# A change to a kernel

A Trainium2 kernel in raw Bass. Each change is traced through the code before it is run; then its result is given, and at the end why.

## The inputs

From the reference program:

~~~python
D_MODEL = 1024
BATCH = 1
SEQ = 256
DEPTH = 2
DEC_BATCH = 8
DEC_SEQ = 8
PAST_LEN = 256
PAGE_SIZE = 128
N_RET_LAYERS = DEPTH // 2
N_MOBA_LAYERS = DEPTH - N_RET_LAYERS
RET_HEADS = 4
RET_DK = D_MODEL // RET_HEADS
RET_DV = 2 * RET_DK
RET_VW = RET_HEADS * RET_DV
RET_CHUNK = 128
ROPE_BASE = 10000.0
MOBA_HEADS = 8
MOBA_HD = D_MODEL // MOBA_HEADS
MOBA_W = MOBA_HEADS * MOBA_HD
MOBA_BLOCK = 256
MOBA_TOPK = 3
MOBA_Q_BLOCK = 64
REL_BUCKETS = 32
REL_MAX_DIST = 128
EPS = 1e-6
kernel_name = "yoco_retention_moba_step"
_drawn_inputs = setup_inputs
def setup_inputs(seed: int = 0) -> dict:
    key = jax.random.key(seed)
    ks = jax.random.split(key, 20)
    n_pages = PAST_LEN // PAGE_SIZE
    n_used = DEC_BATCH * n_pages
    n_phys = n_used + n_used // 4
    def nrm(k, shape, scale):
        return jax.random.normal(k, shape, jnp.float32) * scale
    def gain(k, shape):
        return 1.0 + 0.02 * jax.random.normal(k, shape, jnp.float32)
    ret_in_w = 2 * RET_HEADS * RET_DK + 2 * RET_VW
    return {
        "x_prompt": nrm(ks[0], (BATCH, SEQ, D_MODEL), 1.0),
        "x_sample": nrm(ks[1], (DEC_BATCH, DEC_SEQ, D_MODEL), 1.0),
        "state_ret": nrm(ks[2], (N_RET_LAYERS, DEC_BATCH, RET_HEADS, RET_DK, RET_DV), RET_DK ** -0.5),
        "cache_k": nrm(ks[3], (n_phys, PAGE_SIZE, MOBA_HEADS, MOBA_HD), 1.0),
        "cache_v": nrm(ks[4], (n_phys, PAGE_SIZE, MOBA_HEADS, MOBA_HD), 1.0),
        "page_table": jax.random.permutation(ks[5], n_phys)[:n_used].reshape(DEC_BATCH, n_pages).astype(jnp.int32),
        "ret_norm_w": gain(ks[6], (N_RET_LAYERS, D_MODEL)),
        "ret_w_in": nrm(ks[7], (N_RET_LAYERS, D_MODEL, ret_in_w), D_MODEL ** -0.5),
        "ret_gn_w": gain(ks[8], (N_RET_LAYERS, RET_HEADS, RET_DV)),
        "ret_w_out": nrm(ks[9], (N_RET_LAYERS, RET_VW, D_MODEL), RET_VW ** -0.5),
        "kv_norm_w": gain(ks[10], (D_MODEL,)),
        "w_kv": nrm(ks[11], (D_MODEL, 2 * MOBA_W), D_MODEL ** -0.5),
        "k_norm_w": gain(ks[12], (MOBA_HD,)),
        "moba_norm_w": gain(ks[13], (N_MOBA_LAYERS, D_MODEL)),
        "moba_w_in": nrm(ks[14], (N_MOBA_LAYERS, D_MODEL, 2 * MOBA_W), D_MODEL ** -0.5),
        "q_norm_w": gain(ks[15], (N_MOBA_LAYERS, MOBA_HD)),
        "moba_w_out": nrm(ks[16], (N_MOBA_LAYERS, MOBA_W, D_MODEL), MOBA_W ** -0.5),
        "rel_bias": nrm(ks[17], (REL_BUCKETS, MOBA_HEADS), 0.5),
    }
def setup_inputs(seed=0):
    import zlib
    import numpy as np
    out = dict(_drawn_inputs(seed))
    spreads = {}
    factors = {'ret_gn_w': 5.472,
     'kv_norm_w': 2.907,
     'k_norm_w': 3.073,
     'moba_norm_w': 8.0,
     'q_norm_w': 8.0}
    for name, (base, spread) in spreads.items():
        noise = np.random.default_rng([zlib.crc32(name.encode()), seed]).standard_normal(out[name].shape)
        drawn = base * np.exp(spread * noise) if base else spread * noise
        out[name] = __import__('jax').numpy.asarray(drawn.astype(out[name].dtype))
    for name, factor in factors.items():
        out[name] = (out[name] * factor).astype(out[name].dtype)
    return out
~~~

## The kernel

This version passes the check below. Parts that the changes do not touch are left out, as marked.

~~~python
import math
from contextlib import ExitStack
import numpy as np
import concourse.bass as bass
from concourse import mybir
F32 = mybir.dt.float32
F32R = mybir.dt.float32r
I32 = mybir.dt.int32
ALU = mybir.AluOpType
ACT = mybir.ActivationFunctionType
AX = mybir.AxisListType
P = 128
D = 1024
KT = D // P
TP, TS = 256, 64
T = TP + TS
NSEQ, NEW = 8, 8
RH, DK, DV = 4, 256, 512
MH, HD = 8, 128
PAST, PAGE = 256, 128
NPG = PAST // PAGE
EPS = 1e-6
MASKED = -1e30
BUCKETS, MAX_DIST = 32, 128
CW = 2048
RAW = 3
NST = 8
NCP = 4
FAR = PAST + NEW - 1
LINE = 392
TOK = [(0, P), (P, P), (TP, TS)]
PAIRED = ("rv", "mk", "mv", "mo")
TILES = {"rq": 2, "rk": 2, "rv": 3, "rg": 2, "ro": 2, "mq": 2, "mk": 3, "mv": 3, "mg": 2, "mo": 3}
LOG_DECAY = [math.log1p(-(2.0 ** (-5 - h))) for h in range(RH)]
C_COS, C_SIN = 0, T
C_DS = 2 * T
C_QD = C_DS + RH * TS
C_KDP = C_QD + RH * TS
C_KDS = C_KDP + 2 * RH
C_SEL = C_KDS + RH
C_SB = C_SEL + TS
C_DT = C_SB
C_N = C_DT + RH * TP
def shape_constants():
    half = DK // 2
    inv = np.float32(10000.0) ** (-np.arange(half, dtype=np.float32) / half)
    pos = np.concatenate([np.arange(TP), PAST + np.tile(np.arange(NEW), NSEQ)]).astype(np.float32)
    ang = (pos[None, :] * inv[:, None].astype(np.float32)).astype(np.float32).astype(np.float64)
    lg = np.array(LOG_DECAY)
    scale = DK ** -0.5
# ... lines 51 to 77 left out
def kp_banks(n):
    return (6, 7) if n % 2 else (3, 4)
def sb_bank(pair):
    return (6, 3, 5, 5)[pair]
def tile_order(kind, a, b):
    return (2, 0, 1) if (kind, a, b) == ("mo", 1, 1) else tuple(range(TILES[kind]))
def make_schedule():
    chunks, steps, use, used = [], [], {}, [0] * 8
    def fill(bank, *key):
        use[(*key, bank)] = used[bank]
        used[bank] += 1
# ... lines 89 to 145 left out
    def states(h):
        return [[("XC", h, 0)], [("UP", h, 0)], [("UP", h, 1)], [("XC", h, 1)], [("UP", h, 2)], [("UP", h, 3)],
                [("FX", h), ("GNA", h), ("SG", h)], [("US", h)], [("SS", h)], [("SR", h), ("SM", h)]]
    for kt in range(KT):
# ... lines 150 to 160 left out
    def halves(g):
        return [(g[2 * n], g[2 * n + 1]) for n in range(len(g) // 2)]
    g = [[] for _ in range(32)]
    for at, step in ((0, ("XC", 3, 0)), (1, ("SH", 2)), (2, ("XC", 3, 1)), (4, ("FX", 3)), (4, ("GNA", 3)), (5, ("SG", 3)),
                     (6, ("SS", 3)), (8, ("SR", 3)), (9, ("SM", 3)), (11, ("SH", 3)), (13, ("UP", 3, 0)), (16, ("UP", 3, 1)),
                     (19, ("UP", 3, 2)), (22, ("UP", 3, 3)), (24, ("US", 3))):
# ... lines 167 to 180 left out
    for kt in range(KT + 1):
# ... lines 182 to 233 left out
def build(nc, a):
# ... lines 235 to 237 left out
    with ctx:
        def sb(name, shape, dt=F32, stack=ctx):
            return stack.enter_context(nc.sbuf_tensor(name, shape, dt))
        def sem(name):
            return ctx.enter_context(nc.semaphore(name))
# ... lines 243 to 245 left out
        xT = sb("xT", [P, KT, T])
        xn_hi = sb("xn_hi", [P, KT, T + TS], F32R)
        xn_lo = sb("xn_lo", [P, KT, T], F32R)
        ym_hi = sb("ym_hi", [P, KT, T], F32R)
        ym_lo = sb("ym_lo", [P, KT, T], F32R)
        scr = sb("scr", [P, KT, T])
        eye = sb("eye", [P, 2 * P + 4])
        ident, ones, own = eye[:, 0:P], eye[:, P:2 * P], eye[:, 2 * P:2 * P + 4]
        wcols = sb("wcols", [P, 48])
        eps = sb("eps", [P, 2])
        rsb = sb("rsb", [P, T])
        rms = sb("rms", [P, 4])
        pages = sb("pages", [1, NSEQ * NPG], I32)
        W_RET, W_KV, W_MOBA, W_GN, W_Q = 0, 8, 16, 24, 40
        ret = ExitStack()
        def rb(name, shape, dt=F32):
            return sb(name, shape, dt, ret)
        st = rb("st", [P, NST, 2 * DV])
# ... lines 264 to 266 left out
        raw_qk = rb("raw_qk", [P, 2, 2, T])
# ... lines 268 to 281 left out
        gs = rb("gs", [P, 4, T])
# ... lines 283 to 294 left out
        def mb(name, shape, dt=F32):
            return sb(name, shape, dt, moba)
# ... lines 297 to 326 left out
        bank = [ctx.enter_context(nc.psum_tensor(f"bank{i}", [P, 512], F32)) for i in range(8)]
        v_rows = nc.dram_tensor("v_rows", (NSEQ, 4, NEW, DV), F32, kind="Internal").ap()
        k_rows = nc.dram_tensor("k_rows", (NSEQ, 4, NEW, DK), F32, kind="Internal").ap()
        one_line = nc.dram_tensor("bias_line", (MH, LINE), F32, kind="Internal").ap()
        scratch = nc.dram_tensor("bias_lines", (P, MH, LINE), F32, kind="Internal").ap()
        x_loaded = [sem(f"x_loaded{t}") for t in range(3)]
        eye_loaded, wrow_loaded, cst_loaded = sem("eye_loaded"), sem("wrow_loaded"), sem("cst_loaded")
        roots_done, diag_done, wcols_done = sem("roots_done"), sem("diag_done"), sem("wcols_done")
        first_w_loaded, silu_done = sem("first_w_loaded"), sem("silu_done")
# ... lines 336 to 342 left out
        x_hi_done, x_lo_done = sem("x_hi_done"), sem("x_lo_done")
# ... lines 344 to 355 left out
        act_steps, dve_steps, pool_steps = sem("act_steps"), sem("dve_steps"), sem("pool_steps")
# ... lines 357 to 374 left out
            def __init__(self, eng, s):
                self.eng, self.s, self.n = eng, s, 0
            def __call__(self, ins):
                ins.then_inc(self.s, 1)
                self.n += 1
            def wait(self):
                self.eng.wait_ge(self.s, self.n)
        def await_free(pe, b, *key):
            if use[(*key, b)]:
                pe.wait_ge(bank_read[b], use[(*key, b)])
        def await_full(eng, b, *key):
            eng.wait_ge(bank_full[b], use[(*key, b)] + 1)
        def await_read(eng, b, *key):
            eng.wait_ge(bank_read[b], use[(*key, b)] + 1)
        def await_lo(eng, c, n):
            if c == 0 and n >= 2:
                eng.wait_ge(first_lo_done, n - 1)
            else:
                eng.wait_ge(w_lo_done, 4 * c + n + 1 - (2 if c else 0))
        def await_ks(eng, n):
            if n < 0:
                return
            if n % 8 == 7:
                await_full(eng, 5, "PS", n // 8)
            else:
                eng.wait_ge(ks_done, n + 1 - (n + 1) // 8)
        def window(n, bb):
            return wide[:, n, 24 * bb:24 * bb + 32]
        def x_pieces(c):
            return KT // 2 if chunks[c][0] in PAIRED else KT
        hi_parts = [s for s in steps if s[0] in ("YA", "PG")]
        lo_parts = [s for s in steps if s[0] in ("YB", "PG")]
        def y_hi(*step):
            return 3 * KT + hi_parts.index(step) + 1
        def y_lo(*step):
            return 3 * KT + lo_parts.index(step) + 1
        def await_ret_over(eng):
            for s in range(RH * NSEQ - NST, RH * NSEQ):
                eng.wait_ge(st_stored[s % NST], 16 * (s // NST + 1))
            eng.wait_ge(fin_stored, 16 * RH)
            eng.wait_ge(y_lo_done, RH)
        def qz_at(d):
            flat = qz[:, 256 * d:256 * d + 272].rearrange("p (g x) -> p g x", x=136)
            return flat[:, :, 0:P].rearrange("p g (j m) -> p g j m", m=32)[:, :, :, 0:NEW]
        def y_now(h):
            return raw_qk.ap().rearrange("p a e t -> p (a e) t") if h == 2 else scr[:, 0:4, :]
        def y_parts(h):
            k0 = 4 * (h % 2)
            hi, lo = (ym_hi, ym_lo) if h < 2 else (xn_hi, xn_lo)
            return hi[:, k0:k0 + 4, 0:T], lo[:, k0:k0 + 4, :]
        def up_bank(b, d):
            return (6, 7, 3, 4)[2 * (b % 2) + d]
        def tile_use(kind, i):
            c = [k for k, x in enumerate(chunks) if x[0] == kind and (kind not in PAIRED or x[2])][i // TILES[kind]]
            return next((s[3], *s[:3]) for s in steps if s[:3] == ("TILE", c, i % TILES[kind]))
        def await_chunk_used(eng, c):
            if chunks[c][0] in PAIRED and chunks[c][2] == 0:
                eng.wait_ge(pair_half, sum(x[0] in PAIRED and x[2] == 0 for x in chunks[0:c + 1]))
            else:
                await_full(eng, *next((s[3], *s[:3]) for s in steps if s[:3] == ("TILE", c, TILES[chunks[c][0]] - 1)))
# ... lines 435 to 448 left out
        def chunk_view(buf, c, s):
            return buf[:, s, :].rearrange("p (k n) -> p k n", k=x_pieces(c))
# ... lines 451 to 453 left out
        def out_rows(name):
            p, s = a[f"{name}_prompt"], a[f"{name}_sample"]
            if name != "y":
                p, s = p.rearrange("b t h d -> b t (h d)"), s.rearrange("b t h d -> b t (h d)")
            return [p[0, 0:P], p[0, P:TP], s.rearrange("b t d -> (b t) d")]
# ... lines 459 to 461 left out
        def _(sp):
            n_stored = [0]
            skew = MH * LINE - 1
            def store(dst, src):
                sp.dma_start(dst, src).then_inc(stored, 16)
                n_stored[0] += 16
            def load_chunk(c):
                if c >= nchunks:
                    return
                if c >= RAW:
                    await_lo(sp, c - RAW, 1)
                    await_lo(sp, c - RAW, 3)
                to, src = chunk_view(w_raw, c, c % RAW), chunk_source(c)
                if c == 0:
                    sp.dma_start(to[:, 0:KT // 2], src[:, 0:KT // 2]).then_inc(first_w_loaded, 16)
                    to, src = to[:, KT // 2:KT], src[:, KT // 2:KT]
                sp.dma_start(to, src).then_inc(w_loaded[c % RAW], 16)
            def load_state(s):
                if s >= RH * NSEQ:
                    return
                if s >= NST:
                    sp.wait_ge(st_stored[s % NST], 16 * (s // NST))
                elif s < 3:
                    await_full(sp, KT - 1, "X", KT - 1)
                    sp.wait_ge(roots_done, 2)
                sp.dma_start(st[:, s % NST, :].rearrange("p (k e) -> p k e", k=2),
                             st_dram[s % NSEQ, s // NSEQ]).then_inc(st_loaded[s % NST], 16)
            def store_state(s):
                for d in range(2):
                    await_read(sp, up_bank(s, d), "UP", s // NSEQ, s % NSEQ // 2)
                sp.dma_start(st_out[s % NSEQ, s // NSEQ],
                             st[:, s % NST, :].rearrange("p (k e) -> p k e", k=2)).then_inc(st_stored[s % NST], 16)
            def load_pair(pair):
                load_state(2 * pair)
                load_state(2 * pair + 1)
            def store_pair(pair):
                store_state(2 * pair)
                store_state(2 * pair + 1)
            def load_page(n):
                m, vals = n % 16, n >= 16
                if n >= 16 + NCP:
                    sp.wait_ge(pv_done, n - 15 - NCP)
                elif n >= NCP:
                    await_full(sp, kp_banks(n - NCP)[1], "KP", n - NCP)
                page = sp.value_load(pages[0:1, m:m + 1], min_val=0, max_val=a["cache_k"].shape[0] - 1)
                src = a["cache_v"] if vals else a["cache_k"]
                sp.dma_start(cache[:, n % NCP, :], src[bass.ds(page, 1)].rearrange("o p h d -> p (o h d)"))\
                    .then_inc(cache_loaded[n % NCP], 16)
            for t, (c0, m) in enumerate(TOK):
                sp.dma_start(st[0:m, t, :], x_rows[t]).then_inc(x_loaded[t], 16)
                if t == 0:
                    sp.dma_start(eye[:, :], a["c_eye"]).then_inc(eye_loaded, 16)
            sp.wait_ge(x_loaded[0], 16)
            load_chunk(0)
            load_chunk(1)
            sp.dma_start(cst[:, :], a["c_ret"][:, 0:C_SB]).then_inc(cst_loaded, 16)
            sp.dma_start(dt[:, :], a["c_ret"][:, C_DT:C_DT + TP]).then_inc(dt_loaded, 16)
            sp.dma_start(hot[:, :], a["c_hot"]).then_inc(table_loaded, 16)
            sp.dma_start(relb[:, :], a["rel_bias"]).then_inc(table_loaded, 16)
            for step in steps:
                kind = step[0]
                if kind == "CHUNK":
                    c = step[1]
                    load_chunk(c + 2)
                    if c == 3:
                        await_read(sp, 6, "BT")
                        sp.dma_start(one_line, line[:, :]).then_inc(line_stored, 16)
                        sp.dma_start(pages[:, :], a["page_table"].rearrange("b n -> (b n)").rearrange("(o n) -> o n", o=1))\
# ... lines 530 to 540 left out
                elif kind == "KT":
# ... lines 542 to 545 left out
                    for term, src in enumerate((vs_hi, vs_lo, vs_hi, vs_lo)):
                        sp.dma_start(v_rows[:, term], src[:, :].bitcast(F32)).then_inc(v_rows_stored, 16)
                    if h:
                        load_pair(4 * h + 3)
                elif kind == "SC":
# ... lines 551 to 554 left out
                    for term, src in enumerate((ks_hi, ks_hi, ks_lo, ks_lo)):
                        sp.dma_start(k_rows[:, term], src[:, :].bitcast(F32)).then_inc(k_rows_stored, 16)
                    sp.wait_ge(v_rows_stored, 64 * (h + 1))
                    if h:
# ... lines 559 to 608 left out
                elif kind == "KX" and step[1] % 2 == 0:
                    p = step[1] // 2
                    for t, (c0, m) in enumerate(TOK):
                        await_read(sp, *tile_use("mk", 3 * p + t))
                        sp.dma_start(k_out[t][:, 512 * p:512 * p + 512], rows[0:m, t, :]).then_inc(rows_stored, 16)
                elif kind == "SN":
# ... lines 615 to 617 left out
                elif kind == "YA" and step[1] == 0:
                    for t in range(3):
                        await_read(sp, *tile_use("mv", 3 + t))
                    for t, (c0, m) in enumerate(TOK):
                        store(v_out[t], mvp[:, t, :] if t < 2 else mvs[0:TS, :])
                elif kind == "TILE" and chunks[step[1]][0] == "mo":
                    p, t = chunks[step[1]][1], step[2]
                    await_read(sp, *tile_use("mo", 3 * p + t))
                    sp.dma_start(y_out[t][:, 512 * p:512 * p + 512], rows[0:TOK[t][1], t, :]).then_inc(rows_stored, 16)
            for s in range(RH * NSEQ - NST, RH * NSEQ):
                sp.wait_ge(st_stored[s % NST], 16 * (s // NST + 1))
            sp.wait_ge(fin_stored, 16 * RH)
            sp.wait_ge(rows_stored, 4 * 48)
            sp.wait_ge(stored, n_stored[0])
        @block.tensor
        def _(pe):
            def close(mm, b):
                mm.then_inc(bank_full[b], 1)
            def project(step):
                c, i, b, k0, k1 = step[1:]
                kind, h, part = chunks[c]
                paired = kind in PAIRED
                base = KT // 2 * part if paired else 0
                whole = c + 1 if paired and part == 0 else c
                tiles = [(i, b)]
                if c == 0:
                    if i == 1:
                        return
                    tiles = [(0, b), (1, tile_use("rq", 1)[0])]
                    await_free(pe, *tile_use("rq", 1))
                if base + k0 == 0:
                    await_free(pe, b, "TILE", whole, i)
                hi, lo = chunk_view(w_hi, c, c % 2), chunk_view(w_lo, c, c % 2)
                x_hi, x_lo = xn_hi[:, :, 0:T], xn_lo
                if kind in ("mq", "mg") or (kind, h) == ("ro", 0):
                    x_hi, x_lo = ym_hi, ym_lo
                first = {"rq": 8, "mq": 16, "mk": 24}.get(kind) if h == 0 and i == 0 else None
                stacked = paired and i == 2
                if stacked and h == 0 and k0 == 0:
                    pe.wait_ge(stack_done, {"rv": 1, "mk": 2, "mv": 2, "mo": 3 + part}[kind])
                for wk in range(k0, k1):
                    k = base + wk
                    if i == tile_order(*chunks[c])[0] and paired:
                        await_lo(pe, c, wk)
                    elif i == 0 and not paired and k % 2 == 0:
                        await_lo(pe, c, k // 2)
# ... lines 664 to 670 left out
                    if first:
                        pe.wait_ge(x_lo_done, first - 8 + k + 1)
                    if kind == "mo" and h == 0 and i == 0:
                        pe.wait_ge(x_lo_done, y_lo("YB", k))
                    for n, (w, x) in enumerate(((hi, x_hi), (hi, x_lo), (lo, x_hi))):
                        flags = {"start": k == 0 and n == 0, "stop": k == KT - 1 and n == 2 and kind != "mo"}
# ... lines 677 to 696 left out
            for step in steps:
                kind = step[0]
                if kind == "X":
                    pe.wait_ge(eps_done, 1)
                    for n in range(5):
                        pe.matmul(bank[7][:, 0:TP], qz[:, 0:P], qz[:, 0:TP], start=True, stop=True)
                    pe.wait_ge(eye_loaded, 16)
                    for t, (c0, m) in enumerate(TOK):
                        pe.wait_ge(x_loaded[t], 16)
                        for kt in range(KT):
                            mm = pe.transpose(bank[kt][:, c0:c0 + m], st[0:m, t, P * kt:P * kt + P], ident[0:m, 0:m])
                            if t == 2 and kt == 3:
                                pe.wait_ge(wrow_loaded, 16 * 5)
                                mm = pe.transpose(bank[3][:, 384:425], wrow[:, :], ident[0:41, 0:41])
                            if t == 2 and kt < KT - 1:
                                close(mm, kt)
                    for n in range(12):
                        mm = pe.matmul(bank[7][:, 384:512], qz[:, 0:P], qz[:, 0:P], start=True, stop=True)
                    close(mm, 7)
                elif kind == "RP":
                    pe.wait_ge(diag_done, 1)
                    await_free(pe, 3, *step)
                    for t, (c0, m) in enumerate(TOK):
                        mm = pe.matmul(bank[3][:, c0:c0 + m], ones[0:m, :], diag[0:m, t, 0:m], start=True, stop=True)
                    close(mm, 3)
                elif kind == "NS":
                    kt = step[1]
                    if kt == 1:
                        await_free(pe, 5, "NORM", 1)
                    if kt < KT - 2:
                        pe.wait_ge(pair_sum_done, kt // 2 + 1)
                    else:
                        pe.wait_ge(sq_done, RH + kt + 1)
                    mm = pe.matmul(bank[5][:, 0:T], ones, scr[:, kt, :], start=kt == 1, stop=kt == KT - 1)
                    if kt == KT - 1:
# ... lines 732 to 753 left out
                elif kind == "OP":
                    h = step[1]
                    await_read(pe, 5, "SC", h)
                    for i in range(3 * h, 3 * h + 3):
                        await_read(pe, *tile_use("rv", i))
                    for e in range(4):
                        b = 6 + e // 2
# ... lines 761 to 947 left out
        def _(act):
            done = Steps(act, act_steps)
            def lower_half(dst, b):
                act.activation(dst, bank[b][TS:P, :], ACT.Copy).then_inc(half_done, 1)
            def split_hi(c, n):
                if c >= nchunks:
                    return
                if c == 0 and n == 0:
                    act.wait_ge(first_w_loaded, 16)
                elif n == (2 if c == 0 else 0):
                    act.wait_ge(w_loaded[c % RAW], 16 * (c // RAW + 1))
                    if c >= 2:
                        await_chunk_used(act, c - 2)
                part = slice(CW // 4 * n, CW // 4 * (n + 1))
                act.activation(w_hi[:, c % 2, part], w_raw[:, c % RAW, part], ACT.Copy).then_inc(w_hi_done, 1)
            for r0, name, n in ((W_RET, "ret_norm_w", 8), (W_KV, "kv_norm_w", 8), (W_MOBA, "moba_norm_w", 8),
                                (W_GN, "ret_gn_w", 16), (W_Q, "q_norm_w", 1)):
# ... lines 965 to 970 left out
            for step in steps:
# ... lines 972 to 981 left out
                elif kind == "W":
                    kt = step[1]
                    await_read(act, *tile_use("ro", KT + kt))
                    if kt == 0:
                        await_full(act, *tile_use("ro", KT - 1))
                    act.activation(ym_hi[:, kt, :], xT[:, kt, :], ACT.Copy, scale=wcols[:, W_MOBA + kt:W_MOBA + kt + 1])\
                        .then_inc(x_hi_done, 1)
                elif kind == "SQ":
                    kt = step[1]
                    await_read(act, *tile_use("ro", KT + kt))
                    if kt == 0:
                        act.wait_ge(y_lo_done, RH)
                    act.activation(scr[:, kt, :], xT[:, kt, :], ACT.Square).then_inc(sq_done, 1)
                elif kind == "RMS":
                    await_full(act, 5, "NORM", 1)
                    act.activation(rsb[:, :], bank[5][:, 0:T], ACT.Sqrt, bias=eps[:, 0:1], scale=1.0 / D)\
                        .then_inc(bank_read[5], 1)
                elif kind == "NB":
# ... lines 1000 to 1002 left out
                    if kt == 0:
                        await_full(act, *tile_use("ro", 2 * KT - 1))
                    act.wait_ge(unsplit_done, kt + 1)
                    act.activation(xn_hi[:, kt, 0:T], scr[:, kt, :], ACT.Copy).then_inc(x_hi_done, 1)
                elif kind == "ST":
                    n = step[1]
                    act.wait_ge(x_lo_done, (8, 24, y_lo("PG", 0), y_lo("PG", 1))[n])
                    if n:
                        await_full(act, *tile_use(*(("rv", 11), ("mv", 5), ("mv", 5))[n - 1]))
                    ks_at = slice(0, KT) if n < 2 else slice(4 * n - 8, 4 * n - 4)
                    act.activation(xn_hi[:, ks_at, T:T + TS], xn_lo[:, ks_at, TP:T].bitcast(F32), ACT.Copy).then_inc(stack_done, 1)
                elif kind == "ME":
                    head = step[1]
                    await_read(act, *tile_use("mq", head))
                    if head >= 2:
                        act.wait_ge(qs_done, head - 1)
                    act.activation(sqp[:, head % 2, :], ps[:, head % 2, 0:TP], ACT.Square)
                    act.activation(sqs[:, :, head, :], ps[:, head % 2, TP:T].rearrange("p (g m) -> p g m", g=2), ACT.Square)
                    if head == 0:
                        act.wait_ge(wide_cleared, 1)
                    act.activation(spread[:, 2 * head:2 * head + 2, :, :],
                                   ps[:, head % 2, TP:T].rearrange("p (g b t) -> p g b t", g=2, t=NEW), ACT.Copy,
                                   scale=wcols[:, W_Q:W_Q + 1])
                    act.activation(mqT[:, head, :], ps[:, head % 2, :], ACT.Copy, scale=wcols[:, W_Q:W_Q + 1])\
                        .then_inc(q_done, 1)
                elif kind == "X":
                    done(act.activation(rms[:, 3:4], eps[:, 0:1], ACT.Sqrt))
                    flat = scr.ap().rearrange("p k t -> p (k t)")
                    for t in range(2):
                        act.wait_ge(x_loaded[t], 16)
                        done(act.activation(flat[:, D * t:D * t + D], st[:, t, :], ACT.Square, accum_out=rms[:, t:t + 1]))
                elif kind == "NORM":
                    def scaled(kt):
                        w = wcols[:, W_RET + kt:W_RET + kt + 1]
                        if kt % 2:
                            await_read(act, kt, "X", kt)
                            act.activation(xn_hi[:, kt, 0:T], xT[:, kt, :], ACT.Copy, scale=w).then_inc(x_hi_done, 1)
                            return
                        await_full(act, kt, "X", kt)
                        act.activation(xT[:, kt, :], bank[kt][:, 0:T], ACT.Copy).then_inc(bank_read[kt], 1)
                        act.activation(xn_hi[:, kt, 0:T], bank[kt][:, 0:T], ACT.Copy, scale=w).then_inc(x_hi_done, 1)
                    act.wait_ge(wcols_done, 1)
                    scaled(0)
                    split_hi(0, 0)
                    scaled(1)
                    scaled(2)
                    split_hi(0, 1)
                    done.wait()
                    act.wait_ge(x_loaded[2], 16)
                    done(act.activation(flat[0:TS, 0:D], st[0:TS, 2, :], ACT.Square, accum_out=rms[0:TS, 2:3]))
                    scaled(3)
                    done.wait()
                    act.activation(rms[:, 0:2], rms[:, 0:2], ACT.Sqrt, bias=eps[:, 0:1], scale=1.0 / D).then_inc(roots_done, 1)
                    act.activation(rms[0:TS, 2:3], rms[0:TS, 2:3], ACT.Sqrt, bias=eps[0:TS, 0:1], scale=1.0 / D)\
                        .then_inc(roots_done, 1)
                    scaled(4)
                    split_hi(0, 2)
                    scaled(5)
                    scaled(6)
                    split_hi(0, 3)
                    scaled(7)
                elif kind == "TILE":
                    c, i, b = step[1:]
                    what, h, part = chunks[c]
                    if what in ("ro", "mq"):
                        continue
                    if what == "mo" and i == 1:
                        continue
                    if what == "mg":
                        g = 2 * h + i
                        await_read(act, b, *step[:3])
                        if g < 2:
                            act.wait_ge(rows_stored, 48 * 2)
                        else:
                            act.wait_ge(gate_done, g - 1)
                        act.activation(th[:, g % 2, :], scr[:, g, :], ACT.Tanh, scale=0.5).then_inc(tanh_done, 1)
                        continue
                    if what in ("rq", "rk"):
                        continue
                    await_full(act, b, *step[:3])
                    if what == "rv" and i < 2:
                        if h:
                            await_full(act, 4, "SF", h - 1)
                        else:
                            act.wait_ge(diag_done, 1)
                        act.activation(vp[:, i, :], bank[b][:, :], ACT.Copy, scale=rms[:, i:i + 1]).then_inc(bank_read[b], 1)
                    elif what == "rv":
                        if h:
                            await_full(act, 5, "OSI", h - 1)
                            act.wait_ge(vs_lo_done, h)
                        lower_half(vs[:, :], b)
                        if h:
                            act.wait_ge(v_rows_stored, 64 * h)
                        await_read(act, b, *step[:3])
                        act.activation(vs_hi[:, :], vs[:, :], ACT.Copy, scale=rms[0:TS, 2:3]).then_inc(vs_hi_done, 1)
                    elif what == "rg":
                        await_read(act, b, *step[:3])
                        act.activation(gs[:, 2 * part + i, :], gs[:, 2 * part + i, :], ACT.Silu).then_inc(silu_done, 1)
                    elif what == "mk":
                        m = TOK[i][1]
                        src = bank[b]
                        if i == 2:
                            src = rows[:, i, :]
                            if h:
                                act.wait_ge(rows_stored, 48)
                                await_full(act, 7, "KX", 1)
                            lower_half(rows[0:TS, i, :], b)
                            act.wait_ge(sum_done, h + 1)
                        act.activation(key_sq[0:m, :], src[0:m, :], ACT.Square).then_inc(key_sq_done, 1)
                        act.wait_ge(key_sum_done, nk + 1)
                        act.activation(kss[0:m, nk % 2, :], kss[0:m, nk % 2, :], ACT.Sqrt, bias=eps[0:m, 0:1], scale=1.0 / HD)\
                            .then_inc(kss_done, 1)
                        nk += 1
# ... lines 1116 to 1142 left out
                elif kind == "OP":
                    h = step[1]
                    if h == 0:
                        act.wait_ge(x_lo_done, KT)
                    elif h < RH - 1:
                        act.wait_ge(y_lo_done, h)
# ... lines 1149 to 1161 left out
                elif kind == "GNA":
                    h = step[1]
                    await_read(act, 5, "FX", h)
                    act.activation(scr[:, 4:8, :], scr[:, 0:4, :], ACT.Square).then_inc(sq_done, 1)
                elif kind == "SS":
                    h = step[1]
# ... lines 1168 to 1174 left out
                        await_full(act, *tile_use("rg", 15))
# ... lines 1176 to 1227 left out
                elif kind == "YA":
                    h = step[1]
                    if h == 0:
                        await_full(act, *tile_use("mv", 5))
                    act.wait_ge(yf_done, h + 1)
                    act.activation(xn_hi[:, h, 0:TP], yf[:, h % 2, :], ACT.Copy).then_inc(x_hi_done, 1)
                elif kind == "PG":
                    hs = slice(4 * step[1], 4 * step[1] + 4)
                    act.wait_ge(yfs_done, step[1] + 1)
                    await_full(act, *tile_use("mv", 5))
                    act.activation(xn_hi[:, hs, TP:T], yfs[:, hs, :], ACT.Copy).then_inc(x_hi_done, 1)
        @block.vector
        def _(dve):
            done = Steps(dve, dve_steps)
            def split_lo(c, n):
                if c >= nchunks:
                    return
                part = slice(CW // 4 * n, CW // 4 * (n + 1))
                dve.wait_ge(w_hi_done, 4 * c + n + 1)
                dve.tensor_tensor(w_lo[:, c % 2, part], w_raw[:, c % RAW, part], w_hi[:, c % 2, part].bitcast(F32),
                                  ALU.subtract).then_inc(w_lo_done, 1)
            def normed(kt, col, src):
                dve.scalar_tensor_tensor(scr[:, kt, :], src, wcols[:, col + kt:col + kt + 1], rsb[:, :],
                                         ALU.mult, ALU.mult).then_inc(unsplit_done, 1)
            def lower(kt):
                dve.wait_ge(x_hi_done, kt + 1)
                dve.tensor_tensor(xn_lo[:, kt, :], scr[:, kt, :], xn_hi[:, kt, 0:T].bitcast(F32), ALU.subtract)\
                    .then_inc(x_lo_done, 1)
            n_half = [0]
            def upper_half(dst, b):
                n_half[0] += 1
                dve.wait_ge(half_done, n_half[0])
                return dve.tensor_tensor(dst, bank[b][0:TS, :], dst, ALU.add)
            nk = 0
            for step in steps:
                kind = step[0]
                if kind == "WS":
                    split_lo(*step[1:])
                elif kind == "X":
                    await_full(dve, 3, "X", 3)
                    dve.tensor_copy(wcols[:, 0:41], bank[3][:, 384:425]).then_inc(wcols_done, 1)
                    dve.wait_ge(wcols_done, 1)
                elif kind == "NORM":
                    def keep(kt):
                        await_full(dve, kt, "X", kt)
                        dve.tensor_copy(xT[:, kt, :], bank[kt][:, 0:T]).then_inc(bank_read[kt], 1)
                    def scaled_lo(kt):
                        dve.wait_ge(x_hi_done, kt + 1)
                        dve.scalar_tensor_tensor(xn_lo[:, kt, :], xT[:, kt, :], wcols[:, W_RET + kt:W_RET + kt + 1],
                                                 xn_hi[:, kt, 0:T].bitcast(F32), ALU.mult, ALU.subtract).then_inc(x_lo_done, 1)
                    keep(1)
                    scaled_lo(0)
                    split_lo(0, 0)
                    keep(3)
                    scaled_lo(1)
                    scaled_lo(2)
                    split_lo(0, 1)
                    keep(5)
                    scaled_lo(3)
                    dve.wait_ge(roots_done, 2)
                    done(dve.reciprocal(rms[:, 0:2], rms[:, 0:2]))
                    done(dve.reciprocal(rms[0:TS, 2:3], rms[0:TS, 2:3]))
                    done.wait()
                    dve.wait_ge(eye_loaded, 16)
                    for t, (c0, m) in enumerate(TOK):
                        ins = dve.tensor_scalar(diag[0:m, t, 0:m], ident[0:m, 0:m], rms[0:m, t:t + 1], None, ALU.mult)
                    ins.then_inc(diag_done, 1)
                    keep(7)
                    for kt in range(4, KT):
                        scaled_lo(kt)
                elif kind == "RP":
                    await_full(dve, 3, *step)
                    dve.tensor_copy(rin[:, :], bank[3][:, 0:T]).then_inc(bank_read[3], 1)
                    await_read(dve, 3, *step)
                elif kind == "W":
                    kt = step[1]
                    dve.wait_ge(x_hi_done, KT + kt + 1)
                    dve.scalar_tensor_tensor(ym_lo[:, kt, :], xT[:, kt, :], wcols[:, W_MOBA + kt:W_MOBA + kt + 1],
                                             ym_hi[:, kt, :].bitcast(F32), ALU.mult, ALU.subtract).then_inc(x_lo_done, 1)
                elif kind == "RMS":
                    await_read(dve, 5, "NORM", 1)
                    done(dve.reciprocal(rsb[:, :], rsb[:, :]))
                    done.wait()
                elif kind == "NB":
                    kt = step[1]
                    if kt < KT:
                        normed(kt, W_KV, xT[:, kt, :])
                    if kt:
                        dve.wait_ge(x_hi_done, 2 * KT + kt)
                        dve.tensor_tensor(xn_lo[:, kt - 1, :], scr[:, kt - 1, :], xn_hi[:, kt - 1, 0:T].bitcast(F32),
                                          ALU.subtract).then_inc(x_lo_done, 1)
                elif kind == "ME":
                    head = step[1]
                    b = tile_use("mq", head)[0]
                    await_full(dve, *tile_use("mq", head))
                    if head >= 2:
                        dve.wait_ge(q_done, head - 1)
                    dve.tensor_tensor(ps[:, head % 2, :], bank[b][:, 0:T], rsb[:, :], ALU.mult).then_inc(bank_read[b], 1)
                elif kind == "TILE":
                    c, i, b = step[1:]
                    what, h, part = chunks[c]
                    if what == "ro":
                        n = 2 * part + i
                        await_full(dve, b, *step[:3])
                        if h:
                            await_read(dve, *tile_use("ro", n))
                        dve.tensor_tensor(xT[:, n, :], xT[:, n, :], bank[b][:, 0:T], ALU.add).then_inc(bank_read[b], 1)
                    elif what in ("rq", "rk"):
                        qk = int(what == "rk")
                        await_full(dve, b, *step[:3])
                        if h:
                            dve.wait_ge(rot_done, 2 * h - 1 + qk)
                        dve.tensor_tensor(raw_qk[:, qk, i, :], bank[b][:, 0:T], rin[:, :], ALU.mult).then_inc(bank_read[b], 1)
                    elif what == "rg":
                        await_full(dve, b, *step[:3])
                        if h == 0:
                            dve.wait_ge(line_stored, 16)
                        else:
                            dve.wait_ge(gated_done, h)
                        dve.tensor_tensor(gs[:, 2 * part + i, :], bank[b][:, 0:T], rin[:, :], ALU.mult).then_inc(bank_read[b], 1)
                    elif what == "rv" and i == 2:
                        upper_half(vs[:, :], b).then_inc(bank_read[b], 1)
                    elif what == "mv" and i == 2:
                        upper_half(mvs[0:TS, 512 * h:512 * h + 512], b).then_inc(bank_read[b], 1)
                    elif what == "mg":
                        await_full(dve, b, *step[:3])
                        dve.tensor_tensor(scr[:, 2 * h + i, :], bank[b][:, 0:T], rsb[:, :], ALU.mult).then_inc(bank_read[b], 1)
                    elif what == "mk":
                        m = TOK[i][1]
# ... lines 1357 to 1363 left out
                        if nk >= 2:
                            await_read(dve, *tile_use("mk", nk - 2))
                        dve.tensor_reduce(kss[0:m, nk % 2, :], key_sq[0:m, :].rearrange("p (h d) -> p h d", d=HD), AX.X, ALU.add)\
                            .then_inc(key_sum_done, 1)
                        dve.wait_ge(kss_done, nk + 1)
                        done(dve.reciprocal(kss[0:m, nk % 2, :], kss[0:m, nk % 2, :]))
                        done.wait()
                        if h:
                            dve.wait_ge(rows_stored, 48)
# ... lines 1373 to 1384 left out
                elif kind == "SC":
# ... lines 1386 to 1395 left out
                    dve.scalar_tensor_tensor(s2[:, :], bank[5][0:TS, TP + P:TP + P + TS], rms[0:TS, 2:3],
                                             cst[0:TS, C_DS + TS * h:C_DS + TS * h + TS], ALU.mult, ALU.mult).then_inc(bank_read[5], 1)
                elif kind == "UP":
                    h, pair = step[1:]
                    for q in range(4):
# ... lines 1401 to 1403 left out
                        dve.scalar_tensor_tensor(state, state, math.exp(NEW * LOG_DECAY[h]), bank[up_bank(b, d)][:, :],
                                                 ALU.mult, ALU.add).then_inc(bank_read[up_bank(b, d)], 1)
                elif kind == "FX":
                    await_full(dve, 5, *step)
                    new = scr[:, 0:4, TP:T]
                    dve.tensor_tensor(new, new, bank[5][:, 0:4 * TS].rearrange("p (e i) -> p e i", e=4), ALU.add)\
                        .then_inc(bank_read[5], 1)
                elif kind == "SR":
                    await_read(dve, 5, "SS", step[1])
                    done(dve.reciprocal(rsb[:, :], rsb[:, :]))
                    done.wait()
                elif kind == "GNA":
                    dve.wait_ge(sq_done, step[1] + 1)
                    done(dve.tensor_tensor(scr[:, 4:6, :], scr[:, 4:6, :], scr[:, 6:8, :], ALU.add))
                    done.wait()
                    dve.tensor_tensor(scr[:, 4, :], scr[:, 4, :], scr[:, 5, :], ALU.add).then_inc(sq_sum_done, 1)
                elif kind == "SG":
                    h = step[1]
                    dve.wait_ge(silu_done, 4 * h + 4)
                    dve.wait_ge(sq_done, h + 1)
                    for e in range(4):
                        w = wcols[:, W_GN + 4 * h + e:W_GN + 4 * h + e + 1]
                        ins = dve.scalar_tensor_tensor(scr[:, e, :], scr[:, e, :], w, gs[:, e, :], ALU.mult, ALU.mult)
                    ins.then_inc(gated_done, 1)
                elif kind == "SM":
                    dve.wait_ge(gated_done, step[1] + 1)
                    if step[1] == 2:
                        dve.wait_ge(rot_done, 2 * RH)
                    dve.tensor_tensor(y_now(step[1]), scr[:, 0:4, :],
                                      rsb[:, :].rearrange("p (o t) -> p o t", o=1).broadcast_to((P, 4, T)), ALU.mult)\
                        .then_inc(y_done, 1)
                elif kind == "SH":
                    h = step[1]
                    dve.wait_ge(y_hi_done, h + 1)
# ... lines 1438 to 1442 left out
                elif kind == "BT":
                    await_full(dve, 6, *step)
                    done(dve.memset(line[:, :], MASKED))
                    done.wait()
                    dve.tensor_copy(line[:, 0:FAR + 1], bank[6][0:MH, 0:FAR + 1]).then_inc(bank_read[6], 1)
                elif kind == "QR":
                    await_read(dve, 7, "QSS")
                    done(dve.reciprocal(rsq[:, :], rsq[:, :]))
                    done.wait()
                elif kind == "KP":
                    n = step[1]
# ... lines 1454 to 1468 left out
                elif kind == "SA":
# ... lines 1470 to 1488 left out
                    else:
                        done(ins)
                        done.wait()
                    dve.tensor_reduce(nmxs[:, p:p + 1], ps[:, p % 2, :], AX.X, ALU.max, negate=True).then_inc(sa_max, 1)
                elif kind == "SD":
# ... lines 1494 to 1623 left out
_OUTS = [("y_prompt", (1, TP, D)), ("y_sample", (NSEQ, NEW, D)),
# ... lines 1625 to 1627 left out
def kernel(**inputs):
# ... lines 1629 to 1634 left out
    for name, v in given.items():
        arrays[f"in_{name}"] = v
        aps[name] = nc.dram_tensor(f"in_{name}", v.shape, mybir.dt.from_np(v.dtype), kind="ExternalInput").ap()
    for name, shape in _OUTS:
        aps[name] = nc.dram_tensor(f"out_{name}", shape, F32, kind="ExternalOutput").ap()
# ... lines 1640 to 1643 left out
~~~

## The check

Each version is built for the chip and then run in the instruction-level simulator with its race detector on. The run must end, and the outputs must be finite and agree with the reference within bounds. A version can fail by a data race, a semaphore race, a deadlock, NaN or inf, wrong values, a read of memory that it has not written, or a refusal by the build. The simulator fills memory that was never written with NaN and refuses most reads of bytes that still belong to an earlier tile.

## Change 1, to the kernel above

~~~diff
--- before.py
+++ after.py
@@ -511,7 +511,7 @@
                 sp.dma_start(st[0:m, t, :], x_rows[t]).then_inc(x_loaded[t], 16)
                 if t == 0:
                     sp.dma_start(eye[:, :], a["c_eye"]).then_inc(eye_loaded, 16)
-            sp.wait_ge(x_loaded[0], 16)
+            sp.wait_ge(x_loaded[1], 16)
             load_chunk(0)
             load_chunk(1)
             sp.dma_start(cst[:, :], a["c_ret"][:, 0:C_SB]).then_inc(cst_loaded, 16)
@@ -645,6 +645,7 @@
                         return
                     tiles = [(0, b), (1, tile_use("rq", 1)[0])]
                     await_free(pe, *tile_use("rq", 1))
+                    pe.wait_ge(x_hi_done, 2)
                 if base + k0 == 0:
                     await_free(pe, b, "TILE", whole, i)
                 hi, lo = chunk_view(w_hi, c, c % 2), chunk_view(w_lo, c, c % 2)
@@ -710,7 +711,7 @@
                                 mm = pe.transpose(bank[3][:, 384:425], wrow[:, :], ident[0:41, 0:41])
                             if t == 2 and kt < KT - 1:
                                 close(mm, kt)
-                    for n in range(12):
+                    for n in range(4):
                         mm = pe.matmul(bank[7][:, 384:512], qz[:, 0:P], qz[:, 0:P], start=True, stop=True)
                     close(mm, 7)
                 elif kind == "RP":
@@ -1033,37 +1034,41 @@
                         done(act.activation(flat[:, D * t:D * t + D], st[:, t, :], ACT.Square, accum_out=rms[:, t:t + 1]))
                 elif kind == "NORM":
                     def scaled(kt):
-                        w = wcols[:, W_RET + kt:W_RET + kt + 1]
-                        if kt % 2:
-                            await_read(act, kt, "X", kt)
-                            act.activation(xn_hi[:, kt, 0:T], xT[:, kt, :], ACT.Copy, scale=w).then_inc(x_hi_done, 1)
-                            return
                         await_full(act, kt, "X", kt)
+                        act.activation(xn_hi[:, kt, 0:T], bank[kt][:, 0:T], ACT.Copy,
+                                       scale=wcols[:, W_RET + kt:W_RET + kt + 1]).then_inc(x_hi_done, 1)
+                    def keep(kt):
                         act.activation(xT[:, kt, :], bank[kt][:, 0:T], ACT.Copy).then_inc(bank_read[kt], 1)
-                        act.activation(xn_hi[:, kt, 0:T], bank[kt][:, 0:T], ACT.Copy, scale=w).then_inc(x_hi_done, 1)
+                    act.wait_ge(x_loaded[2], 16)
+                    done(act.activation(flat[0:TS, 0:D], st[0:TS, 2, :], ACT.Square, accum_out=rms[0:TS, 2:3]))
+                    done.wait()
+                    act.activation(rms[:, 0:2], rms[:, 0:2], ACT.Sqrt, bias=eps[:, 0:1], scale=1.0 / D).then_inc(roots_done, 1)
+                    act.activation(rms[0:TS, 2:3], rms[0:TS, 2:3], ACT.Sqrt, bias=eps[0:TS, 0:1], scale=1.0 / D)\
+                        .then_inc(roots_done, 1)
                     act.wait_ge(wcols_done, 1)
                     scaled(0)
                     split_hi(0, 0)
                     scaled(1)
                     scaled(2)
                     split_hi(0, 1)
-                    done.wait()
-                    act.wait_ge(x_loaded[2], 16)
-                    done(act.activation(flat[0:TS, 0:D], st[0:TS, 2, :], ACT.Square, accum_out=rms[0:TS, 2:3]))
                     scaled(3)
-                    done.wait()
-                    act.activation(rms[:, 0:2], rms[:, 0:2], ACT.Sqrt, bias=eps[:, 0:1], scale=1.0 / D).then_inc(roots_done, 1)
-                    act.activation(rms[0:TS, 2:3], rms[0:TS, 2:3], ACT.Sqrt, bias=eps[0:TS, 0:1], scale=1.0 / D)\
-                        .then_inc(roots_done, 1)
+                    split_hi(0, 2)
+                    keep(3)
                     scaled(4)
-                    split_hi(0, 2)
                     scaled(5)
+                    split_hi(0, 3)
                     scaled(6)
-                    split_hi(0, 3)
                     scaled(7)
+                    keep(2)
+                    for kt in range(4, KT):
+                        keep(kt)
                 elif kind == "TILE":
                     c, i, b = step[1:]
                     what, h, part = chunks[c]
+                    if what in ("rq", "ro") and i == 1 and (what == "ro" or h) and part == 0 and (what == "rq" or h == 0):
+                        last = h - 1 if what == "rq" else RH - 1
+                        await_read(act, *tile_use("rg", 4 * last + 3))
+                        act.activation(gs[:, 2:4, :], gs[:, 2:4, :], ACT.Silu).then_inc(silu_done, 1)
                     if what in ("ro", "mq"):
                         continue
                     if what == "mo" and i == 1:
@@ -1078,6 +1083,11 @@
                         act.activation(th[:, g % 2, :], scr[:, g, :], ACT.Tanh, scale=0.5).then_inc(tanh_done, 1)
                         continue
                     if what in ("rq", "rk"):
+                        continue
+                    if what == "rg":
+                        if part == 1 and i == 0:
+                            await_read(act, *tile_use("rg", 4 * h + 1))
+                            act.activation(gs[:, 0:2, :], gs[:, 0:2, :], ACT.Silu).then_inc(silu_done, 1)
                         continue
                     await_full(act, b, *step[:3])
                     if what == "rv" and i < 2:
@@ -1095,9 +1105,6 @@
                             act.wait_ge(v_rows_stored, 64 * h)
                         await_read(act, b, *step[:3])
                         act.activation(vs_hi[:, :], vs[:, :], ACT.Copy, scale=rms[0:TS, 2:3]).then_inc(vs_hi_done, 1)
-                    elif what == "rg":
-                        await_read(act, b, *step[:3])
-                        act.activation(gs[:, 2 * part + i, :], gs[:, 2 * part + i, :], ACT.Silu).then_inc(silu_done, 1)
                     elif what == "mk":
                         m = TOK[i][1]
                         src = bank[b]
@@ -1268,32 +1275,30 @@
                     dve.tensor_copy(wcols[:, 0:41], bank[3][:, 384:425]).then_inc(wcols_done, 1)
                     dve.wait_ge(wcols_done, 1)
                 elif kind == "NORM":
-                    def keep(kt):
+                    def scaled_lo(kt):
+                        dve.wait_ge(x_hi_done, kt + 1)
+                        src = xT[:, kt, :] if kt < 2 else bank[kt][:, 0:T]
+                        dve.scalar_tensor_tensor(xn_lo[:, kt, :], src, wcols[:, W_RET + kt:W_RET + kt + 1],
+                                                 xn_hi[:, kt, 0:T].bitcast(F32), ALU.mult, ALU.subtract).then_inc(x_lo_done, 1)
+                    for kt in range(2):
                         await_full(dve, kt, "X", kt)
                         dve.tensor_copy(xT[:, kt, :], bank[kt][:, 0:T]).then_inc(bank_read[kt], 1)
-                    def scaled_lo(kt):
-                        dve.wait_ge(x_hi_done, kt + 1)
-                        dve.scalar_tensor_tensor(xn_lo[:, kt, :], xT[:, kt, :], wcols[:, W_RET + kt:W_RET + kt + 1],
-                                                 xn_hi[:, kt, 0:T].bitcast(F32), ALU.mult, ALU.subtract).then_inc(x_lo_done, 1)
-                    keep(1)
-                    scaled_lo(0)
-                    split_lo(0, 0)
-                    keep(3)
-                    scaled_lo(1)
-                    scaled_lo(2)
-                    split_lo(0, 1)
-                    keep(5)
-                    scaled_lo(3)
                     dve.wait_ge(roots_done, 2)
                     done(dve.reciprocal(rms[:, 0:2], rms[:, 0:2]))
                     done(dve.reciprocal(rms[0:TS, 2:3], rms[0:TS, 2:3]))
+                    for kt in range(2):
+                        await_read(dve, kt, "X", kt)
+                    scaled_lo(0)
+                    split_lo(0, 0)
+                    scaled_lo(1)
                     done.wait()
                     dve.wait_ge(eye_loaded, 16)
                     for t, (c0, m) in enumerate(TOK):
                         ins = dve.tensor_scalar(diag[0:m, t, 0:m], ident[0:m, 0:m], rms[0:m, t:t + 1], None, ALU.mult)
                     ins.then_inc(diag_done, 1)
-                    keep(7)
-                    for kt in range(4, KT):
+                    scaled_lo(2)
+                    split_lo(0, 1)
+                    for kt in range(3, KT):
                         scaled_lo(kt)
                 elif kind == "RP":
                     await_full(dve, 3, *step)
@@ -1419,7 +1424,7 @@
                     dve.tensor_tensor(scr[:, 4, :], scr[:, 4, :], scr[:, 5, :], ALU.add).then_inc(sq_sum_done, 1)
                 elif kind == "SG":
                     h = step[1]
-                    dve.wait_ge(silu_done, 4 * h + 4)
+                    dve.wait_ge(silu_done, 2 * h + 2)
                     dve.wait_ge(sq_done, h + 1)
                     for e in range(4):
                         w = wcols[:, W_GN + 4 * h + e:W_GN + 4 * h + e + 1]
~~~

### Trace

1. Hunks in order.
 - SP: the wait before `load_chunk(0)` moves from `x_loaded[0]` to `x_loaded[1]`.
 - PE project, c==0: adds `pe.wait_ge(x_hi_done, 2)`.
 - PE X: 12 dummy matmuls into bank 7 become 4.
 - ACT NORM: third square and both roots move to the front. `scaled(kt)` reads `bank[kt]` for all kt. `keep(kt)` on ACT writes `xT` for kt 2..7 and increments `bank_read`. One `done.wait()` is dropped.
 - ACT TILE: Silu on `gs` goes in pairs, `silu_done` 2 per head instead of 4. The `rg` branch is replaced.
 - DVE NORM: copies banks 0 and 1 only. `scaled_lo` reads `bank[kt]` for kt>=2. `diag` moves before `scaled_lo(2)`.
 - DVE SG: threshold `2 * h + 2`.

2. SP. `x_loaded[1]` gets one DMA of 16, already issued by the loop above, so the wait is met. The first chunk is only later. ACT waits `first_w_loaded` as before; closed.

3. PE c==0. `x_hi_done` reaches 2 from ACT `scaled(0)` and `scaled(1)`. Those need `wcols_done` and `bank_full[0]`, `bank_full[1]`, which PE has closed in X. No cycle. The wait covers ACT's reads of banks 0 and 1, which no longer carry a `bank_read` increment. The tile banks of `rq` come from the left-out schedule.

4. PE dummies. The range [384:512] of bank 7 holds no transpose output, and `close(mm, 7)` still follows the last one. Four matmuls change only time.

5. ACT step counter. In X: dummy Sqrt gives 1, square t=0 gives 2, square t=1 gives 3. In NORM the third square gives 4, then `done.wait()` waits for `act_steps` >= 4. The roots read `rms[:, 0:2]` and `rms[0:64, 2:3]` after that wait, so their accumulators are complete. `roots_done` reaches 2, which DVE and SP wait for, and SP's overwrite of `st` slots 0..2 therefore follows all three squares.

6. Is the third square ordered with the first? In X, `flat[:, D * t:D * t + D]` with t=0 writes elements 0..1023 of all 128 partitions of `scr`. The third writes `flat[0:TS, 0:D]`: elements 0..1023 of partitions 0..63. These are the same bytes, 64 x 4096 B. The removed text had `done.wait()` (n=3) before `act.wait_ge(x_loaded[2], 16)` and the third square. In the new text only the `x_loaded[2]` wait stands between square t=1 and the third, and that semaphore is raised by a DMA, not by a square. The surviving `done.wait()` comes after the overlapping write. Nothing waits for count 2 in between.

7. Does queue order alone close step 6? ScalarE's queue is strict FIFO by the Trainium skill's PSUM page, which speaks of the order of the queue. Its Vector page shows that consecutive instructions on one engine can overlap, and its ScalarE page says that back-to-back ACTIVATEs overlap by about 93 ns. Here a 1024-element square separates the two, so the values would probably be harmless on the chip. An explicit ordering edge for a write after a write is still missing. The same kernel places one in `done(dve.memset(line[:, :], MASKED))`, `done.wait()`, `tensor_copy(line...)`. Whether the detector credits FIFO order for two writes is not settled by the printed lines; suspicion remains open.

8. Banks 0 and 1. DVE copies `bank[0]` after `bank_full[0]`, once `wcols_done` is 1. ACT `scaled(0)` reads `bank[0]` after the same two conditions. Is either ordered behind the other? DVE waits `roots_done` only after the copies, and ACT waits nothing from them. The two reads of one bank on all quadrants are unordered. The Trainium skill's PSUM page counts read against read by two engines as a collision. Previously only one engine read each bank: DVE copied odd banks and ACT worked from `xT`, while ACT alone read even ones.

9. Banks 2..7. First case kt=3: ACT runs `scaled(3)`, `split_hi(0, 2)`, `keep(3)`. `x_hi_done`=4 lets DVE `scaled_lo(3)` read `bank[3]`, with no edge to `keep(3)` reading it too. Middle kt=5: ACT `scaled(5)` raises 6 and `keep(5)` comes later; same. Last kt=7: `scaled(7)` raises 8, then keep(2), keep(4)..keep(7) run while DVE does scaled_lo(4)..(7). All pairs are unordered.

10. Release of those banks. `bank_read[kt]` now comes from ACT `keep(kt)` only, while `scaled_lo(kt)` on DVE also reads the bank. For bank 3 the next writer is RP: it waits `diag_done` and `bank_read[3]` >= 1. `diag_done` is raised before `scaled_lo(2)` and `scaled_lo(3)`. Those two waits do not cover DVE's read of bank 3. An earlier PE wait on `x_lo_done` >= 4 inside `project` (`first` = 8, so k+1) would cover it if RP stands after k=3; RP's place is in left-out lines, so this is not decided. Writers issued after all of chunk 0 have seen `x_lo_done` 8.

11. DVE copies 0 and 1: `await_read(dve, kt, "X", kt)` closes the `xT` write before `scaled_lo(0)` and `scaled_lo(1)` read it. The two reciprocals are closed by `done.wait()` before `diag` reads `rms`.

12. `xT` for kt 2..7 is now written by ACT. `ro` tiles on DVE read it much later. The SG of head 0 waits `silu_done`, raised by ACT activations queued after every `keep`, and by then the banks have been reused through `await_free`. No early reader appears.

13. Silu. Head 0: at `rg` part 1, i=0, `await_read` of `rg` tile 1, then `gs[:, 0:2]`; count 1. At `rq` of head 1, i=1, `await_read` of `rg` tile 3, then `gs[:, 2:4]`; count 2. SG(0) waits 2. Middle, head 2: 5 and 6, SG(2) waits 6. Last, head 3: 7 at `rg`, 8 at `ro` part 0 with `last`=3, tile 15; SG(3) waits 8. The next head's `rg` writes wait `gated_done`. Counts agree. Whether some SG precedes its Silu with a blocking step between them depends on left-out schedule lines.

14. Weighing. The counts for Silu, steps and roots hold, and no deadlock shows. What is left is missing ordering: the two squares over `flat[0:64, 0:1024]` come first, then ACT and DVE reading the same PSUM banks with no edge, then possibly RP against `scaled_lo(3)`. The first rests on whether FIFO order counts, the second on whether read-read collisions are reported. The forecast is a data race, with real room for a pass should both be accepted.

Verdict before the run: it fails with a data race (chance of passing: 42 in 100).

### Result

The version failed with a data race.

~~~text
RaceCondition: Single-core race (core 0)
WRITE(scr) without proper synchronization with prior op WRITE(scr) which is Activation instruction #7, but this WRITE is only synchronized with Activation instructions through #0.
Prior Instruction I-4804 : ACT Activation wait:S[x_loaded0]>=16 out=[dt.float32@scr_set:[[2560, 128], [1, 1024]], dt.float32@rms_set:[[4, 128], [1, 1]]] in=[dt.float32@st_set:[[8192, 128], [1, 1024]], 0, 1, 0] func=ActivationFunctionType.Square  update:S[act_steps]++1
Current Instruction I-4808 : ACT Activation wait:S[x_loaded2]>=16 out=[dt.float32@scr_set:[[2560, 64], [1, 1024]], dt.float32@rms_set+2:[[4, 64], [1, 1]]] in=[dt.float32@st_set+2048:[[8192, 64], [1, 1024]], 0, 1, 0] func=ActivationFunctionType.Square  update:S[act_steps]++1
~~~

## Trying a fix

Step 6 found it: the third square, `I-4808`, overwrites `scr` bytes of `I-4804`, synchronized only through #0. A `done.wait()` ahead of it supplies the edge. Step 10's possible gap, `scaled_lo(3)` against RP on bank 3, gets `x_lo_done` 4.

~~~diff
--- before.py
+++ after.py
@@ -717,4 +717,5 @@
                 elif kind == "RP":
                     pe.wait_ge(diag_done, 1)
+                    pe.wait_ge(x_lo_done, 4)
                     await_free(pe, 3, *step)
                     for t, (c0, m) in enumerate(TOK):
@@ -1040,4 +1041,5 @@
                     def keep(kt):
                         act.activation(xT[:, kt, :], bank[kt][:, 0:T], ACT.Copy).then_inc(bank_read[kt], 1)
+                    done.wait()
                     act.wait_ge(x_loaded[2], 16)
                     done(act.activation(flat[0:TS, 0:D], st[0:TS, 2, :], ACT.Square, accum_out=rms[0:TS, 2:3]))
~~~

The new wait asks `act_steps` for 3, reached by the dummy root and both earlier squares, so the third square follows them. `x_lo_done` reaches 4 without anything from RP, so its wait closes no cycle. The main risks are faults that the first one hid: paired Silu against left-out schedule order, or the reads of one PSUM bank by ACT and DVE without an edge. A pass is more likely than not. Chance of passing: 77 in 100.

The patched version failed with a data race.

~~~text
PsumBankConflict: PSUM bank conflict (core 0): DVE READ(bank0) and the earlier Activation READ(bank0) both use PSUM bank 0, partitions 0-31, and nothing orders them: the earlier instruction is Activation instruction #12 and engine DVE is only synchronized with Activation instructions through #0. Two engines may not access one 2048-byte PSUM bank within the same 32-partition quadrant at the same time, reads included and whether or not their bytes overlap (here partitions 0-127 on Activation and 0-127 on DVE): the bank is one single-ported RAM per partition and the hardware does not arbitrate. On trn2 the NEFF runs to completion and NRT reports TRAINIUM_NC_ERROR_TYPE_PSUM_COLLISION (NRT_EXEC_COMPLETED_WITH_ERR, code 1004), a colliding read can return corrupted data and a colliding Activation or DVE write is mostly dropped; measured for every pairing of a PE write, an Activation read or write and a DVE read or write in one block, clean across quadrants and across banks. Order the two with a semaphore wait, or put them on different banks. (neuron-cc's scheduler fences such pairs, in a pa
~~~

### A second try, on top of the first

The first fault is gone; another that it hid now shows, at a place that steps 8 and 9 named. The message, cut in its closing remark, sets DVE's read of bank 0, synchronized with Activation only through #0, against the earlier Activation read #12, on the same partitions. The lines are `dve.tensor_copy(xT[:, kt, :], bank[kt][:, 0:T])` and ACT's `scaled(0)`, which the change let read without waiting for that copy; bank 1 is alike. For banks 2 to 7, `x_hi_done` puts `scaled_lo(kt)` after `scaled(kt)`, but nothing orders it with `keep(kt)`. A repair can order each pair. ACT can wait for `bank_read` before `scaled(0)` and `scaled(1)`, and for `x_lo_done` of kt+1 before `keep(kt)`. This second place also makes each `bank_read` cover DVE's read, closing step 10.

~~~diff
--- before.py
+++ after.py
@@ -1037,7 +1037,10 @@
                     def scaled(kt):
                         await_full(act, kt, "X", kt)
+                        if kt < 2:
+                            await_read(act, kt, "X", kt)
                         act.activation(xn_hi[:, kt, 0:T], bank[kt][:, 0:T], ACT.Copy,
                                        scale=wcols[:, W_RET + kt:W_RET + kt + 1]).then_inc(x_hi_done, 1)
                     def keep(kt):
+                        act.wait_ge(x_lo_done, kt + 1)
                         act.activation(xT[:, kt, :], bank[kt][:, 0:T], ACT.Copy).then_inc(bank_read[kt], 1)
                     done.wait()
~~~

DVE's copies of banks 0 and 1 need nothing from `scaled`, so ACT's new wait is met. Before `keep(3)`, ACT has raised `x_hi_done` to 4, the roots and enough `w_hi_done`, so DVE can reach `x_lo_done` 4. Before the last keeps, `x_hi_done` is 8. Neither wait closes a cycle. What remains is the paired Silu, whose place against SG rests on left-out schedule lines. A pass is likely. Chance of passing: 82 in 100.

The patched version passed the check.

The pass confirms that the two added waits together order ACT's and DVE's accesses to banks 0 to 7 for the check; the patched version was not run on a chip. They cure the fault. `keep(3)` stands before `scaled(4)`, so ACT is held there until `scaled_lo(3)`. The first try's RP wait on `x_lo_done` is likely redundant now, and no run tested it alone.

## Why change 1 failed

The rule for the first fault comes from its message: two overlapping writes to SBUF by ScalarE need proper synchronization, such as a wait or an explicit drain between them, and queue order is not credited. This does not extend to every engine: the passing kernel's TensorE writes `bank[7][:, 0:TP]` five times in a row with no wait between. The passing kernel had one in the `done.wait()` before the third square, which waited for `act_steps` >= 3.

The rule for the second comes from its message and the Trainium skill's PSUM page: two engines may not access one bank in the same quadrant at once, reads included. Before the change one engine alone read each of these banks: ACT the even ones, and DVE the odd ones, the `wcols` copy out of bank 3 included.

On a chip the two squares likely do no harm (not run): the PSUM page calls ScalarE's queue strict FIFO, and the square's elements look like scratch, since the roots use only the `accum_out` columns of `rms`. Readers of `scr` are partly left out. The unordered bank reads can collide there, with an error and wrong data.

The trace in hindsight. The forecast was right. Step 6 decided it: it saw the two writes with no wait between, and that `done.wait()` (n=3) had gone. Step 3's "no longer" does not fit bank 1, which ACT did not read before the change. The first result settles step 7's doubt: the detector does not credit FIFO order for two ScalarE writes.

Steps 8 and 9 named a second fault, which the first run did not reach and the first try's run confirmed for bank 0. That settles step 14's other doubt: unordered reads of one bank are reported. The patched version orders step 9's pairs too, though no message named them.

Step 10's doubt rested on RP's place, in left-out lines. In the patched version `keep(3)` waits for `x_lo_done` 4, so `bank_read[3]` covers DVE's read. Step 13's open point on SG's order also rested on left-out lines, and the patched version passed with the paired Silu unchanged.

To carry over. When an instruction moves ahead of a step-counter wait on its own engine, check whether its output, a throwaway one included, overlaps an earlier write on that engine that the wait had covered; for ScalarE this checker does not accept queue order instead. When a change lets a second engine read a PSUM bank in a quadrant that another engine reads, order the two reads as well.
